# A change to a kernel

A Trainium2 kernel in raw Bass. Each change is traced through the code before it is run; then its result is given, and at the end why.

## The inputs

From the reference program:

~~~python
D_MODEL = 1024
BATCH = 1
SEQ = 1024
DEPTH = 4
DEC_BATCH = 1
DEC_SEQ = 32
PAST_LEN = 512
CHUNK = 64
N_MIXERS = 3
Q_BLOCK = 128
EPS = 1e-6
NEG = -1e30
MIX_W = D_MODEL
MEM_TOKENS = 256
MEM_HEADS = 4
MEM_HEAD_DIM = 64
MEM_W = MEM_HEADS * MEM_HEAD_DIM
BRANCH_W = MIX_W - MEM_W
GATE_W = MIX_W
A_HEADS = 12
A_HEAD_DIM = 64
A_BAND_CHUNKS = 8
A_PAST_ROWS = A_BAND_CHUNKS * CHUNK
A_REL_CLIP = 128
B_HEADS = 6
B_HEAD_DIM = 64
B_V_DIM = 2 * B_HEAD_DIM
C_HEADS = 12
C_NOPE = 64
C_ROPE = 32
C_V = 64
C_Q_LORA = 384
C_KV_LORA = 256
ROPE_BASE = 10000.0
N_A = (DEPTH + 2) // 3
N_B = (DEPTH + 1) // 3
N_C = DEPTH // 3
IN_A = 3 * A_HEADS * A_HEAD_DIM + MEM_W + GATE_W
IN_B = 2 * B_HEADS * 2 * B_HEAD_DIM + B_HEADS * B_V_DIM + MEM_W + GATE_W
IN_C = C_Q_LORA + C_KV_LORA + C_ROPE + MEM_W + GATE_W
kernel_name = "hybrid_chunk_stream_encoder_step"
~~~

The reference program's inputs, by name, type and shape:

~~~text
x_prompt: float32 [1, 1024, 1024]
x_sample: float32 [1, 32, 1024]
cache_a_k: float32 [2, 1, 512, 12, 64]
cache_a_v: float32 [2, 1, 512, 12, 64]
cache_b_k: float32 [1, 1, 512, 6, 2, 64]
cache_b_v: float32 [1, 1, 512, 6, 128]
cache_c_lat: float32 [1, 1, 512, 256]
cache_c_rope: float32 [1, 1, 512, 32]
cache_mem_k: float32 [4, 1, 256, 4, 64]
cache_mem_v: float32 [4, 1, 256, 4, 64]
mem_prompt: float32 [1, 256, 1024]
norm_g: float32 [4, 1024]
final_g: float32 [1024]
mem_norm_g: float32 [4, 1024]
w_mem_kv: float32 [4, 1024, 512]
w_out: float32 [4, 1024, 1024]
w_in_a: float32 [2, 1024, 3584]
rel_bias_a: float32 [2, 257, 12]
w_in_b: float32 [1, 1024, 3584]
lambda_b: float32 [1, 4, 64]
subln_g_b: float32 [1, 128]
w_in_c: float32 [1, 1024, 1952]
q_norm_g_c: float32 [1, 384]
kv_norm_g_c: float32 [1, 256]
w_uq_c: float32 [1, 384, 1152]
w_ukv_c: float32 [1, 256, 1536]
~~~

## The kernel

This version passes the check below. Parts that the changes do not touch are left out, as marked.

~~~python
import math
from contextlib import ExitStack
import numpy as np
import concourse.bass as bass
from concourse import mybir
F32 = mybir.dt.float32
F32R = mybir.dt.float32r
ALU = mybir.AluOpType
ACT = mybir.ActivationFunctionType
D = 1024
KT = D // 128
SEQ, DEC, PAST = 1024, 32, 512
TOK = SEQ + DEC
KEYS = TOK + PAST
MEMT = 256
CHUNK_TOK = TOK // 3
CHUNK_KEY = KEYS // 4
DEPTH, CHUNK = 4, 64
BAND = 640
EPS = 1e-6
NEG = -1e30
Q_LORA, KV_LORA, ROPE = 384, 256, 32
SCALE_64 = 64.0 ** -0.5
SCALE_C = 96.0 ** -0.5
KINDS = "ABCA"
LAM_INIT = 0.8 - 0.6 * math.exp(-0.3 * 1)
PASSES = ((0, 0), (0, 1), (1, 0))
PV_PASSES = ((0, 0), (1, 0), (0, 1))
G_NORM, G_FINAL, G_MEM, G_SUB, G_Q, G_KV = 0, 32, 40, 72, 73, 76
N_GAINS = 78
PROB = 4928
class Tile:
    def __init__(self, q0, rows, segs, bias0):
        self.q0, self.rows, self.segs, self.bias0 = q0, rows, segs, bias0
        self.width = segs[-1][1] + segs[-1][2]
class Chunk:
    def __init__(self, cells, rects, mults):
        self.cells, self.rects, self.mults = cells, rects, mults
class Unit:
    def __init__(self, job, g, tiles, chunks, q0, qn):
        self.job, self.g, self.tiles, self.chunks = job, g, tiles, chunks
        self.q0, self.qn = q0, qn
        self.size = 2 * sum(t.width for t in tiles)
        self.decoded = g == 4
class Job:
    def __init__(self, n, kind, layer, index, tile):
        self.n, self.kind, self.layer, self.index, self.tile = n, kind, layer, index, tile
        self.v_turned, self.sides = [], {}
        self.units = units_of(self)
class Side:
    def __init__(self, n, weight, k_tiles, what, a, cols, dst, job, chunk, chunks, bank):
        self.n, self.weight, self.k_tiles, self.what = n, weight, k_tiles, what
        self.a, self.cols, self.dst, self.job = a, cols, dst, job
        self.chunk, self.chunks, self.bank = chunk, chunks, bank
        self.before = None
def key_segments(first, count):
    return [(first + a, a, min(512, count - a)) for a in range(0, count, 512)]
def token_chunks(total, size):
    return [(a, min(size, total - a)) for a in range(0, total, size)]
def prompt_tiles(kind, g):
    tiles, spans = [], []
    for t in (2 * g, 2 * g + 1):
        if kind == "M":
            k0, count, bias0 = 0, MEMT, 0
        elif kind == "A":
            k0 = max(0, t - 4)
            count, bias0 = (t + 1 - k0) * 128, 128 * (4 - min(t, 4))
        else:
            k0, count, bias0 = 0, (t + 1) * 128, 128 * (7 - t)
        tiles.append(Tile(128 * t, 128, key_segments(128 * k0, count), bias0))
        spans.append((k0, k0 + count // 128))
    return tiles, spans
def prompt_chunks(kind, spans):
    both = [b for b in range(spans[0][0], spans[1][1]) if all(x <= b < y for x, y in spans)]
    alone = [[b for b in range(x, y) if b not in both] for x, y in spans]
    column = lambda b, t: 128 * (b - spans[t][0])
    chunks = []
    if kind == "B":
        listed = [(b, (0, 1)) for b in both] + [(b, (t,)) for t in range(2) for b in alone[t]]
        for c in range(0, len(listed), 2):
            cells, mults = [], []
            for i, (b, ts) in enumerate(listed[c:c + 2]):
                cells += [(0, t, b, 128, column(b, t), 256 * i + 128 * t) for t in ts]
                mults.append((0, b, 128, 256 * i + 128 * ts[0], 128 * ts[0], 128 * len(ts)))
            chunks.append((cells, mults))
    else:
        for b in both:
            cells = [(lane, t, b, 128, column(b, t), 256 * lane + 128 * t) for lane in range(2) for t in range(2)]
            chunks.append((cells, [(lane, b, 128, 256 * lane, 256 * lane, 256) for lane in range(2)]))
        while any(alone):
            own = [x.pop(0) if x else None for x in alone]
            cells, mults = [], []
            for lane in range(2):
                for t, b in enumerate(own):
                    if b is not None:
                        at = 256 * lane + 128 * t
                        cells.append((lane, t, b, 128, column(b, t), at))
                        mults.append((lane, b, 128, at, at, 128))
            chunks.append((cells, mults))
    out = []
    for cells, mults in chunks:
        rects = []
        for at in sorted(x[5] for x in cells):
            if rects and rects[-1][1] + rects[-1][2] == at:
                rects[-1] = (128, rects[-1][1], rects[-1][2] + 128)
            else:
                rects.append((128, at, 128))
        out.append(Chunk(cells, rects, mults))
    return out
def decoded_unit(job):
    kind = job.kind
    if kind == "M":
        segs, keys = [(MEMT, 0, MEMT)], [(2, 128), (3, 128)]
    else:
        segs, keys = [(TOK, 0, PAST), (SEQ, PAST, DEC)], [(8 + i, 128) for i in range(4)] + [(12, DEC)]
    full = sum(n == 128 for _, n in keys)
    lanes = 1 if kind == "B" else 2
    cells, mults = [], []
    for i, (b, n) in enumerate(keys):
        for lane in range(lanes):
            at = DEC * (full * lane + i) if n == 128 else DEC * (full * lanes + lane)
            cells.append((lane, 0, b, n, 128 * i, at))
            mults.append((lane, b, n, at, 256 * lane, DEC))
    rects = [(128, 0, DEC * full * lanes)]
    if len(keys) > full:
        rects.append((DEC, DEC * full * lanes, DEC * lanes))
    tiles = [Tile(SEQ, DEC, segs, 384 if kind == "B" else 0)]
    return Unit(job, 4, tiles, [Chunk(cells, rects, mults)], SEQ, DEC)
def units_of(job):
    out = []
    for g in (0, 1, 2, 3) if job.kind == "M" else (1, 2, 0, 3):
        tiles, spans = prompt_tiles(job.kind, g)
        out.append(Unit(job, g, tiles, prompt_chunks(job.kind, spans), 256 * g, 256))
    return out + [decoded_unit(job)]
V_TURNS = {"M": [(0, [0, 128, 256, 384], 128)]}
V_TURNS["A"] = V_TURNS["B"] = [(0, [0, 128, 256, 384], 128), (4, [512, 640, 768, 896], 128), (12, [SEQ], DEC)]
V_TURNS["C"] = V_TURNS["A"] + [(8, [TOK, TOK + 128, TOK + 256, TOK + 384], 128)]
THIRDS, QUARTERS, KEY_QUARTERS = (token_chunks(TOK, CHUNK_TOK), token_chunks(TOK, TOK // 4),
                                  token_chunks(KEYS, CHUNK_KEY))
OPERANDS = {
    "M": [("mq", KT, THIRDS)],
    "A": [("q", KT, THIRDS), ("k", KT, THIRDS), ("v", KT, THIRDS)],
    "C": [("uqe", 3, THIRDS), ("uqo", 3, QUARTERS), ("ck", 2, KEY_QUARTERS), ("cv", 2, KEY_QUARTERS)],
}
OPERANDS["B"] = OPERANDS["A"]
C_ORDER = [("uqe", 0), ("ck", 0), ("uqe", 1), ("uqe", 2), ("ck", 1), ("uqo", 0), ("uqo", 1), ("ck", 2), ("uqo", 2),
           ("ck", 3), ("uqo", 3), ("cv", 0), ("cv", 1), ("cv", 2), ("cv", 3)]
C_CONV = {1: [(0, 0)], 2: [(0, 1)], 3: [(0, 2)], 4: [(0, 3), (1, 0)], 5: [(1, 1)], 6: [(1, 2)], 7: [(1, 3)]}
LATENT_ORDER = (5, 0, 1, 2, 3, 4)
BESIDE_LAST = (1, 0, 2, 0, 0)
BESIDE_FIRST = (1, 1, 2, 2, 1)
BESIDE = {"M": (0, 1, 1, 0, 0), "A": (2, 1, 3, 2, 1), "B": (2, 1, 3, 2, 1), "C": (3, 4, 3, 4, 1)}
LATE_GATES = (3, 4, 5)
AHEAD = {"M": 1, "A": 0, "B": 0, "C": 0}
OUT_ORDER = {"C": (6, 7, 0, 1, 2, 3, 4, 5), "A": (6, 0, 1, 2, 3, 4, 5, 7)}
OUT_ORDER["B"] = OUT_ORDER["A"]
OUT_EARLY = {"C": (6,), "A": (6, 0, 1, 2, 3, 4, 5)}
OUT_EARLY["B"] = OUT_EARLY["A"]
OUT_POOL = (6, 0, 1, 2, 3)
OUT_PARTS = {"A": (0, 0, 0, 0, 2, 2, 1, 1, 2, 1), "B": (0, 0, 0, 0, 2, 1, 2, 1, 2, 1)}
OUT_FIRST = 3
TAILS = ((5, 7), (7,), (7,))
TAIL_SLOTS = {(0, 5): 0, (0, 7): 1, (1, 7): 2, (2, 7): 3}
class Plan:
    def __init__(self):
        self.order = []
        self.weights = []
        self.sides = []
        self.jobs = []
        self.n_units = self.n_turns = self.n_pairs = self.n_scores = self.n_phases = 0
        self.bank_held = {0: None, 1: None}
        self.score_bank = {0: None, 1: None}
        self.unit_before = self.unit_done = None
        self.stored = None
        self.last_job, self.last_mixer = {}, {}
        self.last_side = {}
        self.sum_turns = {}
        self.gated = {}
        self.latent = {}
    def phase(self, name, **more):
        more["before"] = dict(turns=self.n_turns, scores=self.n_scores, unit=self.unit_done,
                              side=self.sides[-1] if self.sides else None)
        self.order.append(("phase", self.n_phases, name, more))
        self.n_phases += 1
    def weight(self, source, index, k_tiles, late=False):
        n = len(self.weights)
        self.weights.append((source, index, k_tiles, late))
        return n
    def used(self, *weights):
        for w in weights:
            if w + 2 < len(self.weights) and not self.weights[w + 2][3]:
                self.split(w + 2)
    def split(self, n):
        self.order.append(("wsplit", n))
        if n + 2 < len(self.weights) and not self.weights[n + 2][3]:
            self.order.append(("wload", n + 2))
    def job(self, kind, layer, index, tile):
        j = Job(len(self.jobs), kind, layer, index, tile)
        j.before = self.jobs[-1] if self.jobs else None
        j.stored_before = self.stored
        if kind in "AB":
            self.stored = j
        self.last_job[layer] = j
        if kind != "M":
            self.last_mixer[layer] = j
        self.gated[layer, tile] = j.units[-1]
        self.jobs.append(j)
        for u in j.units:
            u.n = self.n_units
            self.n_units += 1
            u.before = self.unit_before
            self.unit_before = u
            at = 0 if u.n % 2 == 0 else PROB - u.size
            u.at = []
            for t in u.tiles:
                u.at.append((at, at + t.width))
                at += 2 * t.width
            assert u.before is None or u.size + u.before.size <= PROB
        return j
    def side(self, weight, k_tiles, what, a, cols, dst, job, chunk, chunks, bank):
        s = Side(len(self.sides), weight, k_tiles, what, a, cols, dst, job, chunk, chunks, bank)
        s.before, s.unit_before = self.bank_held[bank], self.unit_done
        self.bank_held[bank] = s
        self.sides.append(s)
        return s
    def operand_sides(self, job, bank_of):
        listed = [(what, kt, c, len(chunks), a, n) for what, kt, chunks in OPERANDS[job.kind]
                  for c, (a, n) in enumerate(chunks)]
        if job.kind == "C" and job.index:
            listed.sort(key=lambda x: C_ORDER.index((x[0], x[2])))
        out = []
        for what, kt, c, chunks, a, n in listed:
            s = self.side(job.operand_weights[what], kt, what, a, n, None, job, c, chunks, bank_of(len(out)))
            job.sides.setdefault(what, []).append(s)
            out.append(s)
        return out
    def out_sides(self, layer, weights):
        return [self.side(w, KT - len(TAILS[f]), "opart", a, cols, f, layer, c, 3, 1)
                for f, w in enumerate(weights) for c, (a, cols) in enumerate(THIRDS)]
    def part(self, s, part, parts):
        self.order.append(("part", s, part, parts))
        if s.what == "opart" and part == parts - 1 and s.chunk == s.chunks - 1:
            self.order.append(("tailcopy", s))
        if part == parts - 1 and s.chunk == s.chunks - 1 and s.what != "mem":
            if s.what in ("k", "v"):
                self.order.append((s.what + "store", s.job))
            self.last_side[s.weight] = s
            if s.what == "latent":
                self.latent[s.dst] = s
            self.used(s.weight)
    def scores(self, u, t):
        tile = u.tiles[t]
        n = self.n_scores
        self.n_scores += 1
        banks = (0, 1) if tile.width > 512 else (t % 2,)
        found = [self.score_bank[b] for b in banks if self.score_bank[b] is not None]
        for b in banks:
            self.score_bank[b] = n
        tile.n, tile.after, tile.at = n, max(found) if found else None, 512 * banks[0]
        self.order.append(("S", u, t))
    def times_v(self, u, c):
        if c == 0:
            u.o_before = self.bank_held[0]
            self.bank_held[0] = u
        self.order.append(("pv", u, c))
    def turn(self, u, c):
        u.chunks[c].a, u.chunks[c].p = self.n_turns, self.n_pairs
        self.n_turns += 1
        self.n_pairs += 1
        self.order.append(("turn", u, c))
    def v_turn(self, job, v):
        job.v_turned.append(self.n_turns)
        self.n_turns += 1
        self.order.append(("vt", job, v))
    def memory(self, layer, t):
        self.part(self.side(None, KT, "mem", 0, MEMT, 4 * layer + t, None, t, 4, t % 2), 0, 1)
    def sum_of_squares(self, u):
        u.sum_turn = self.n_turns
        self.sum_turns[self.n_turns] = u
        self.n_turns += 1
        self.order.append(("bsum", u))
    def stream(self, jobs, late=(), out=(), gates=()):
        order = self.order
        first = jobs[0]
        beside = {}
        for j, nxt in zip(jobs, jobs[1:]):
            count, ahead = BESIDE[nxt.kind], AHEAD[nxt.kind]
            if nxt.kind == "M" and j.kind != "M":
                count, ahead = BESIDE_LAST, 0
            if j.kind == "M" and nxt.kind in "AB":
                count, ahead = BESIDE_FIRST, 2
            ends = [ahead + sum(count[:i + 1]) for i in range(5)]
            for u, a, n in zip(j.units, [ahead] + ends, count):
                beside[u.n] = (nxt, a, n)
        units = [u for j in jobs for u in j.units]
        for t in range(2):
            self.scores(units[0], t)
        for v in range(len(V_TURNS[first.kind])):
            self.v_turn(first, v)
        if first.kind in "AB":
            order.append(("vconv", first))
        order += [("N", units[0], 0), ("N", units[0], 1)]
        listed = []
        ahead = 2 if out or gates else AHEAD[jobs[1].kind]
        if ahead:
            listed = self.operand_sides(jobs[1], lambda c: 1)
            listed += [self.side(w, KT, "lgate", a, cols, t, None, c, 3, 1)
                       for t, w in zip(LATE_GATES, gates) for c, (a, cols) in enumerate(THIRDS)]
            for s in listed[:ahead]:
                self.part(s, 0, 1)
        for i, u in enumerate(units):
            nxt = units[i + 1] if i + 1 < len(units) else None
            sides = []
            if u.n in beside:
                job, a, n = beside[u.n]
                if a == 0 and u is job.before.units[0]:
                    listed = self.operand_sides(job, lambda c: 1)
                sides = listed[a:a + n]
            if gates:
                sides = listed[ahead + i:ahead + i + 1]
            if late and u is jobs[-1].units[0]:
                order += [("wload", w) for w in late]
            if out and i >= len(units) - 10:
                count, at = OUT_PARTS[KINDS[u.job.layer]], i - len(units) + 10
                if at == 4:
                    parts_of_out = self.out_sides(u.job.layer, out)
                if at >= 4:
                    sides = parts_of_out[sum(count[:at]):sum(count[:at + 1])]
            self.unit(u, u.before if i else None, nxt, sides, jobs, out)
            if u.job is jobs[-1] and u is u.job.units[3] and u.job.kind == "C":
                order += [("ysplit", u.job.layer, k) for k in OUT_EARLY["C"]]
            if out and u is jobs[-1].units[0] and KINDS[u.job.layer] == "B":
                self.early_y(u.job.layer, (5,))
            if u is jobs[-1].units[2]:
                for w in late:
                    self.split(w)
        last = self.unit_done = units[-1]
        self.times_v(last, len(last.chunks) - 1)
        order += [("evac", last), ("emul", last)]
        if last.job.kind == "B":
            self.sum_of_squares(last)
            order.append(("bmul", last))
    def early_y(self, layer, tiles):
        for k in tiles:
            self.order.append(("ysplit", layer, k))
            if k < OUT_FIRST:
                self.order.append(("xreload", layer, k))
    def unit(self, u, prev, nxt, sides, jobs, out=()):
        order = self.order
        job, n = u.job, len(u.chunks)
        at = job.units.index(u)
        early = {}
        if out and job is jobs[-2]:
            early = {3: {2: (1,)}}.get(at, {})
        following = next((j for j in jobs if j.n == job.n + 1), None)
        parts = [[] for _ in range(n)]
        for i, s in enumerate(sides):
            if n == 2 and len(sides) == 3 and job.kind == "C":
                parts[i > 0].append((s, 0, 1))
                continue
            own = list(range(n))[n * i // len(sides):n * (i + 1) // len(sides)] or [n * i // len(sides)]
            for p, c in enumerate(own):
                parts[c].append((s, p, len(own)))
        two = nxt is not None and len(nxt.tiles) == 2
        turns = [] if job is jobs[0] else list(range(len(V_TURNS[job.kind])))
        after_b = prev is not None and prev.job.kind == "B"
        if at == 4 and following is not None:
            order.append(("bprep", following))
        narrow = two and max(t.width for t in nxt.tiles) <= 512
        late_scores = two and not narrow and nxt.job.kind == "C" and n > 1
        for c in range(n):
            if c == 0 and at == 0 and prev is not None:
                self.times_v(prev, len(prev.chunks) - 1)
            self.turn(u, c)
            if c == 1 and late_scores:
                self.scores(nxt, 1)
            if c == 0:
                if prev is not None:
                    if at:
                        self.times_v(prev, len(prev.chunks) - 1)
                    order.append(("evac", prev))
                if out and job is jobs[-2] and at >= 3:
                    self.early_y(job.layer, (6, 0) if at == 3 else (2, 3))
                if nxt is not None:
                    self.scores(nxt, 0)
                if narrow:
                    self.scores(nxt, 1)
                if prev is not None:
                    order.append(("emul", prev))
                if at == 0 and turns:
                    self.v_turn(job, 0)
                if at == 0 and following is not None:
                    order.append(("kload", following))
                if at == 3 and following is not None:
                    order.append(("bload", following))
                if n == 1 and nxt is not None and not (two and not narrow):
                    order += [("N", nxt, t) for t in range(len(nxt.tiles))]
                if out and job is jobs[-2] and at == 4:
                    self.early_y(job.layer, (4,))
                if out and job is jobs[-1] and at == 0 and KINDS[job.layer] == "A":
                    self.early_y(job.layer, (5,))
                if parts[0]:
                    self.part(*parts[0][0])
                if two and not narrow and not late_scores:
                    self.scores(nxt, 1)
                if n == 1 and two and not narrow:
                    order += [("N", nxt, t) for t in range(2)]
                if n > 1 and nxt is not None:
                    order.append(("N", nxt, 0))
                for x in parts[0][1:]:
                    self.part(*x)
                if at == 1 and job is not jobs[0] and job.kind in "AB":
                    order.append(("vconv", job))
            else:
                if c == 1 and two:
                    order.append(("N", nxt, 1))
                self.times_v(u, c - 1)
                if at == 3 and following is not None and following.kind == "C":
                    order += [("conv", following, part, [i]) for part, i in C_CONV.get(c, [])]
                elif at == 3 and following is not None and c in (1, 3 if n > 4 else 2):
                    order.append(("conv", following, 0 if c == 1 else 1, [0, 1]))
                for x in parts[c]:
                    self.part(*x)
            self.early_y(job.layer, early.get(c, ()))
            if after_b and c == min(1, n - 1):
                self.sum_of_squares(prev)
            if after_b and c == min(3, n - 1):
                order.append(("bmul", prev))
            if at == 0 and len(turns) > 1 and c == min(1, n - 1):
                self.v_turn(job, 1)
            if at == 1 and c < len(turns) - 2:
                self.v_turn(job, c + 2)
            if at == 1 and c == n - 1 and following is not None:
                order.append(("vload", following))
        if at == 3 and following is not None and n == 2:
            order.append(("conv", following, 1, [0, 1]))
def course():
    p = Plan()
    w8 = 16
    layers = []
    for layer, kind in enumerate(KINDS):
        x = dict(kind=kind)
        if kind == "C":
            tiles = [p.weight("w8", w8 + i, KT) for i in (0, 1, 2, 3, 8, 4, 9, 5, 6, 7)]
            x["gates"], x["mq"], x["late_gates"] = tiles[:4] + tiles[5:6], tiles[4:7:2], tiles[7:]
        else:
            tiles = [p.weight("w8", w8 + i, KT) for i in (0, 1, 2, 3, 4, 5, 6, 8, 7)]
            x["gates"], x["mq"] = tiles[:7] + tiles[8:9], tiles[7:8]
        w8 += 10
        if kind == "C":
            x["latents"] = [p.weight("w8", w8 + i, KT) for i in LATENT_ORDER]
            w8 += 6
            source = dict(uqe=("wc_q", 0, 3), uqo=("wc_q", 1, 3), ck=("wc_kv", 0, 2), cv=("wc_kv", 1, 2))
            x["pairs"] = [{what: p.weight(source[what][0], 2 * i + source[what][1], source[what][2])
                           for what in (("uqe", "ck", "uqo", "cv") if i else ("uqe", "uqo", "ck", "cv"))}
                          for i in range(6)]
        else:
            x["pairs"] = [{what: p.weight("w8", w8 + 3 * i + c, KT) for c, what in enumerate("qkv")}
                          for i in range(6)]
            x["mq"].append(p.weight("w8", w8 - 1, KT))
            w8 += 18
        x["out"] = [p.weight("w8", w8 + i, KT, late=kind == "C" and i < 2) for i in range(KT)]
        w8 += KT
        layers.append(x)
    p.phase("memload", layer=0)
    p.phase("xload")
    p.order += [("wload", 0), ("wload", 1)]
    p.phase("norm", what="mem")
    p.order.append(("xsquare", 0))
    for t in range(4):
        p.order += [("mnorm", 0, 2 * t), ("mnorm", 0, 2 * t + 1), ("msplit", 0, t)]
        if t < 3:
            p.order.append(("xsquare", t + 1))
    p.order.append(("xsquare", 4))
    p.split(0)
    p.order.append(("xsquare", 5))
    p.split(1)
    p.order.append(("xsquare", 6))
    p.memory(0, 0)
    p.order.append(("xsquare", 7))
    p.phase("norm", what="h", layer=0)
    ph = p.n_phases - 1
    p.memory(0, 1)
    p.memory(0, 2)
    p.order.append(("hhi", ph, 0))
    p.memory(0, 3)
    p.phase("memstore", layer=0)
    p.order += [("hhi", ph, k) for k in range(1, KT)]
    for layer, x in enumerate(layers):
        kind = x["kind"]
        memory = [p.job("M", layer, j, 6 + j) for j in range(2 if kind == "C" else 1)]
        mixers = [p.job(kind, layer, i, i) for i in range(6)]
        if kind != "C":
            memory.append(p.job("M", layer, 1, 7))
        for j, w in zip(memory, x["mq"]):
            j.operand_weights = dict(mq=w)
        for j, w in zip(mixers, x["pairs"]):
            j.operand_weights = w
        p.phase("operands", layer=layer, kind=kind)
        p.order += [("kload", memory[0]), ("vload", memory[0])]
        p.phase("pair", weights=x["gates"][:2], layer=layer)
        p.used(x["gates"][0])
        p.phase("pair_read", layer=layer)
        p.used(x["gates"][1])
        n = 0
        for t, w in enumerate(x["gates"][2:]):
            if t == len(x["gates"]) - 3:
                for s in p.operand_sides(memory[0], lambda c: (n + c) % 2):
                    p.part(s, 0, 1)
                n += 1
                p.order += [("bprep", memory[0]), ("conv", memory[0], 0, [0, 1]), ("conv", memory[0], 1, [0, 1])]
            for c, (a, cols) in enumerate(THIRDS):
                p.part(p.side(w, KT, "gate", a, cols, t, None, c, 3, n % 2), 0, 1)
                n += 1
        p.order.append(("exp_table", kind))
        if kind == "C":
            p.stream(memory, gates=x["late_gates"])
            p.order.append(("exp_table", "latents"))
            p.phase("latents", weights=x["latents"])
            n = 0
            for t, w in zip(LATENT_ORDER, x["latents"]):
                for c, (a, cols) in enumerate(THIRDS):
                    p.part(p.side(w, KT, "latent", a, cols, t, None, c, 3, n % 2), 0, 1)
                    n += 1
                    p.order += {(3, 0): [("csquare", "cq", 0), ("csquare", "cq", 1)],
                                (3, 1): [("csum", "cq", 0), ("csum", "cq", 1), ("csquare", "cq", 2)],
                                (3, 2): [("csum", "cq", 2), ("croot", "cq")] + [("cscale", "cq", k) for k in range(3)],
                                (4, 0): [("csquare", "lat", 0)],
                                (4, 1): [("csum", "lat", 0)]}.get((t, c), [])
                if t == 5:
                    p.phase("key_rope")
            p.order += [("chalves", "cq", k) for k in range(3)]
            p.order.append(("csquare", "lat", 1))
            p.phase("latent_cache")
            for i, s in enumerate(p.operand_sides(mixers[0], lambda c: c % 2)):
                p.part(s, 0, 1)
                if i == 0:
                    p.order += [("csum", "lat", 1), ("croot", "lat")]
                if i == 2:
                    p.order += [("cscale", "lat", 0), ("cscale", "lat", 1)]
                if i == 4:
                    p.order += [("chalves", "lat", 0), ("chalves", "lat", 1)]
                if i == 10:
                    p.order += [("bprep", mixers[0]), ("conv", mixers[0], 0, [0, 1, 2, 3])]
            p.order.append(("conv", mixers[0], 1, [0, 1, 2, 3]))
            p.stream(mixers, x["out"][:2])
        else:
            p.stream(memory[:1] + mixers + memory[1:], out=x["out"][:OUT_FIRST])
        if layer < DEPTH - 1:
            p.phase("memload", layer=layer + 1)
        first = 0 if kind == "C" else OUT_FIRST
        p.phase("out", layer=layer, weights=x["out"], first=first)
        p.order += [("square", layer, f) for f in range(min(first, 2))]
        p.used(*x["out"][first:first + 2])
        p.order += [("square", layer, f) for f in range(min(first, 2), first + 2)]
        if first and layer < DEPTH - 1:
            p.order += [("msplit", layer + 1, 0), ("mnorm", layer + 1, 0), ("mnorm", layer + 1, 1)]
        for f in range(first + 2, KT):
            p.order.append(("outtile", layer, f, x["out"][f]))
            p.used(x["out"][f])
            p.order.append(("square", layer, f))
            for t in {5: (1,), 6: (2, 3)}.get(f, ()) if first else (f - 2,):
                if t < 4 and layer < DEPTH - 1:
                    p.order += [("msplit", layer + 1, t), ("mnorm", layer + 1, 2 * t), ("mnorm", layer + 1, 2 * t + 1)]
        p.order.append(("outsum", layer, 0))
        if layer < DEPTH - 1:
            p.memory(layer + 1, 0)
        p.order.append(("outsum", layer, 1))
        if layer < DEPTH - 1:
            p.phase("norm", what="h", layer=layer + 1)
            ph = p.n_phases - 1
            for t in range(1, 4):
                p.memory(layer + 1, t)
                p.order.append(("hhi", ph, t - 1))
            p.phase("memstore", layer=layer + 1)
            p.order += [("hhi", ph, k) for k in range(3, KT)]
    p.phase("norm", what="final", layer=DEPTH)
    return p
class Signal:
    def __init__(self, sem):
        self.sem, self.value, self.final, self.values = sem, 0, 0, {}
    def mark(self, *key, by=1):
        self.value += by
        self.values[key] = self.value
        return self.sem
    def upto(self, *key):
        return self.sem, self.values.get(key, 0) if not self.final else self.values[key]
    def all(self):
        return self.sem, self.final
class Counting:
    def __getattr__(self, name):
        return self
    def __call__(self, *args, **more):
        return self
def encoder(nc, x_in, mem_in, w8, wc_q, wc_kv, gains_in, lambda_in, rel_in, kcache, vcache, lat_cache,
            rope_cache, memk_cache, memv_cache, ident_in, dist_in, cmask_in, rope_in, slope_in,
            y_out, k_a, v_a, k_b, v_b, lat_out, rope_out, memkv_out, x_scr, rstd_scr):
    ctx = ExitStack()
    place = [-(-nc.sbuf_base // 64) * 64]
    def sbuf(name, free, dtype=F32, at=None):
        size = 4 * int(np.prod(free))
        where = place[0] if at is None else at
        if at is None:
            place[0] += -(-size // 32) * 32
        return nc.alloc_sbuf_tensor_at(name, [128, *free], dtype, offset=where)
# ... lines 606 to 670 left out
    def halves_of_v(kind, rows, block, n):
        if kind == "B":
            return [split_v(v_flat[0:rows, 128 * (13 * x + block):128 * (13 * x + block + n)]) for x in range(2)]
        return v_hi[0:rows, block:block + n, :, 0:64], v_lo[0:rows, block:block + n]
# ... lines 675 to 679 left out
    s_ps = [ctx.enter_context(nc.psum_tensor(f"scores{i}", [128, 1024], F32)) for i in range(2)]
    t_ps = [ctx.enter_context(nc.psum_tensor(f"turned{i}", [128, 512], F32)) for i in range(2)]
    acc = [ctx.enter_context(nc.psum_tensor(f"acc{i}", [128, 512], F32)) for i in range(2)]
    pair_banks = [s_ps[i // 2][:, 512 * (i % 2):512 * (i % 2) + 512] for i in range(4)] + [t[:, :] for t in t_ps]
    signals = []
    def signal(name):
        signals.append(Signal(ctx.enter_context(nc.semaphore(name))))
        return signals[-1]
# ... lines 688 to 717 left out
    y_hi, y_lo, early_y_lo = signal("y_hi"), signal("y_lo"), signal("early_y_lo")
# ... lines 719 to 730 left out
    out_tile = {w: (m["layer"], f) for t in plan.order if t[0] == "phase" and t[2] == "out"
                for m in (t[3],) for f, w in enumerate(m["weights"]) if f >= m["first"]}
# ... lines 733 to 736 left out
    def norm_plan(what, layer):
        if what == "mem":
            return [mem_x[:, k, :] for k in range(KT)], D, [(0, MEMT)], []
        if what == "h":
            return [], D, THIRDS, [(y_sb[:, k, :], G_NORM + 8 * layer + k, h_v[:, 0, k, :], h_v[:, 1, k, :], None)
                                   for k in range(KT)]
        if what == "final":
            return [], D, THIRDS, [(y_sb[:, k, :], G_FINAL + k, None, None, y_out[k * 128:(k + 1) * 128, :])
                                   for k in range(KT)]
    def latent_steps(what):
        if what == "cq":
            return [(c_tile[k], G_Q + k, cq_v[:, 0, k, :], cq_v[:, 1, k, :]) for k in range(3)], Q_LORA
        return [(c_tile[3 + k], G_KV + k, lat_v[:, 0, k, 0:TOK], lat_v[:, 1, k, 0:TOK]) for k in range(2)], KV_LORA
    def norm_slot(n):
        return raw[n % 2][:, 0:TOK], 2
    def key_parts(job, part):
        if job.kind == "M":
            return (slice(0, 256), slice(0, 2 * MEMT)) if part == 0 else (slice(256, TOK), None)
        return (slice(0, 512), slice(0, 512)) if part == 0 else (slice(512, TOK), slice(512, KEYS))
# ... lines 756 to 769 left out
    def moving(s):
        if s.what == "mem":
            return lambda x, k: (mem_hi, mem_lo)[x][:, k, :]
        src = cq_v if s.what in ("uqe", "uqo") else lat_v if s.what in ("ck", "cv") else h_v
        return lambda x, k: src[:, x, k, s.a:s.a + s.cols]
    def stationary(s):
        if s.what == "mem":
            return mw_hi[:, s.dst % 4, :], mw_lo[:, s.dst % 4, :]
        return w_hi[:, s.weight % 2, :], w_lo[:, s.weight % 2, :]
    def y_lo_of(layer, k):
        if KINDS[layer] != "C" and k in OUT_POOL:
            return early_y_lo.upto(layer, k)
        return y_lo.upto(layer, k)
    def stat_at(u, t):
        return 4 * (u.n % 2) + 2 * t
    def sum_square(u, t):
        at = 32 + 2 * (u.n % 4) + t
        return stat[0:u.tiles[t].rows, at:at + 1]
    def last_turn(job):
        return job.v_turned[-1]
    def sync_program(sp):
# ... lines 791 to 795 left out
        for item in plan.order:
# ... lines 797 to 806 left out
            elif name == "phase":
                _, ph, what, more = item
                if what == "norm":
                    norm_key = ph
                    if more["what"] == "mem":
                        sp.wait_ge(*rooted.upto(ph))
                        sp.dma_start(rstd_scr, mem_rstd[:, :]).then_inc(rstd_stored.mark("mem", by=16), 16)
                    for n, step in enumerate(norm_plan(more["what"], more.get("layer", 0))[3]):
                        if step[4] is not None:
                            sp.wait_ge(*normed.upto(ph, n))
# ... lines 817 to 934 left out
    def scalar_program(act):
# ... lines 936 to 991 left out
        for item in plan.order:
# ... lines 993 to 1008 left out
            elif name == "phase":
                _, ph, what, more = item
                if what == "norm":
                    if more["what"] == "h":
                        h_steps = norm_plan("h", more["layer"])[3]
                    norm(ph, more["what"], more.get("layer", 0))
                elif what == "pair_read":
                    layer = more["layer"]
# ... lines 1017 to 1199 left out
    def vector_program(dve):
# ... lines 1201 to 1214 left out
        def low_half_of_y(layer, k):
            dve.wait_ge(*y_hi.upto(layer, k))
            dve.tensor_tensor(h_v[:, 1, k, :], y_sb[:, k, :], h_v[:, 0, k, :].bitcast(F32),
                              ALU.subtract).then_inc(y_lo.mark(layer, k), 1)
        def rotate(key, x, dst, tmp):
            dve.tensor_tensor(tmp[64:96], x[96:128], rope_v[96:128], ALU.mult)
            dve.tensor_tensor(dst[64:96], x[64:96], rope_v[64:96], ALU.mult).then_inc(rotated.mark(*key, 1), 1)
            dve.wait_ge(*rotated.upto(*key, 1))
            dve.tensor_tensor(dst[64:96], dst[64:96], tmp[64:96], ALU.add).then_inc(rotated.mark(*key, 2), 1)
        for item in plan.order:
            name = item[0]
            if name == "phase":
                _, ph, what, more = item
                if what == "norm":
                    norm_key = ph
                    kind = more["what"]
                    _, _, _, steps = norm_plan(kind, more.get("layer", 0))
                    if steps:
                        dve.wait_ge(*rooted.upto(ph))
# ... lines 1234 to 1337 left out
            elif name == "ysplit":
                _, layer, k = item
                if KINDS[layer] == "C" or k not in OUT_POOL:
                    low_half_of_y(layer, k)
            elif name == "mnorm":
# ... lines 1343 to 1392 left out
                    b0 = tile.bias0 + (BAND * lane if job.kind == "A" else 0)
# ... lines 1394 to 1469 left out
    def pool_program(pool):
# ... lines 1471 to 1473 left out
        for item in plan.order:
# ... lines 1475 to 1517 left out
            elif name == "ysplit":
                _, layer, k = item
                if KINDS[layer] != "C" and k in OUT_POOL:
                    pool.wait_ge(*y_hi.upto(layer, k))
                    pool.tensor_tensor(h_v[:, 1, k, :], y_sb[:, k, :], h_v[:, 0, k, :].bitcast(F32),
# ... lines 1523 to 1529 left out
    def tensor_program(pe):
# ... lines 1531 to 1533 left out
        def held_free(held):
            if isinstance(held, Side) and held.what == "opart":
                pe.wait_ge(*opart_added.upto(held.n))
            elif isinstance(held, Side) and held.what == "lgate":
                pe.wait_ge(*gate_made.upto(held.n))
            elif isinstance(held, Side):
                pe.wait_ge(*(side_turned if held.what in ("uqe", "uqo") else side_read).upto(held.n))
            elif held is not None:
                pe.wait_ge(*(o_gated if held.job.kind == "C" else o_read).upto(held.n))
        def turn_free(a):
            if a in plan.sum_turns:
                pe.wait_ge(*b_logged.upto(plan.sum_turns[a].n))
            elif a >= 0:
                pe.wait_ge(*turned_lo.upto(a))
        def sums(chunks, squares, first, last):
            for c, (a, n) in enumerate(chunks):
                ins = pe.matmul(pair_banks[c][:, 0:n], ones[:, :], squares[:, a:a + n], start=first, stop=last)
            return ins
# ... lines 1552 to 1573 left out
        for item in plan.order:
            name = item[0]
            if name == "phase":
                _, ph, what, more = item
                before = more.get("before")
                if what == "norm":
                    norms[more["what"]] = ph
                    tiles, _, chunks, _ = norm_plan(more["what"], more.get("layer", 0))
                    if tiles and before["scores"]:
                        pe.wait_ge(*scores_biased.upto(before["scores"] - 1, 1))
# ... lines 1584 to 1806 left out
def _feature_tiles(x):
    t, f = x.shape
    return x.T.reshape(f // 128, 128, t).transpose(1, 0, 2)
def _weight_tile(w, columns):
    k = w.shape[0] // 128
    return w[:, columns].reshape(k, 128, 128).transpose(1, 0, 2).reshape(128, k * 128)
# ... lines 1813 to 1829 left out
def kernel(**inputs):
# ... lines 1831 to 1838 left out
    for layer in range(DEPTH):
        w8 += [_weight_tile(a["w_mem_kv"][layer], cols(128 * t)) for t in range(4)]
    swapped = np.r_[ROPE // 2:ROPE, 0:ROPE // 2]
    for layer, kind in enumerate(KINDS):
# ... lines 1843 to 1884 left out
    for name in list(arrays):
        arrays[name] = np.ascontiguousarray(arrays[name])
        aps[name] = nc.dram_tensor(name, arrays[name].shape, F32, kind="ExternalInput").ap()
    for name, shape in outs.items():
        aps[name] = nc.dram_tensor(name, shape, F32, kind="ExternalOutput").ap()
    aps["x_scr"] = [nc.dram_tensor(f"x_scr{i}", (128, KT, TOK), F32, kind="Internal").ap() for i in range(DEPTH - 1)]
    aps["rstd_scr"] = nc.dram_tensor("rstd_scr", (128, MEMT), F32, kind="Internal").ap()
# ... lines 1892 to 1908 left out
~~~

## The check

Each version is built for the chip and then run in the instruction-level simulator with its race detector on. The run must end, and the outputs must be finite and agree with the reference within bounds. A version can fail by a data race, a semaphore race, a deadlock, NaN or inf, wrong values, a read of memory that it has not written, or a refusal by the build. The simulator fills memory that was never written with NaN and refuses most reads of bytes that still belong to an earlier tile.

## Change 1, to the kernel above

~~~diff
--- before.py
+++ after.py
@@ -147,7 +147,7 @@
            ("ck", 3), ("uqo", 3), ("cv", 0), ("cv", 1), ("cv", 2), ("cv", 3)]
 C_CONV = {1: [(0, 0)], 2: [(0, 1)], 3: [(0, 2)], 4: [(0, 3), (1, 0)], 5: [(1, 1)], 6: [(1, 2)], 7: [(1, 3)]}
 LATENT_ORDER = (5, 0, 1, 2, 3, 4)
-BESIDE_LAST = (1, 0, 2, 0, 0)
+BESIDE_LAST = (2, 1, 0, 0, 0)
 BESIDE_FIRST = (1, 1, 2, 2, 1)
 BESIDE = {"M": (0, 1, 1, 0, 0), "A": (2, 1, 3, 2, 1), "B": (2, 1, 3, 2, 1), "C": (3, 4, 3, 4, 1)}
 LATE_GATES = (3, 4, 5)
@@ -156,8 +156,8 @@
 OUT_ORDER["B"] = OUT_ORDER["A"]
 OUT_EARLY = {"C": (6,), "A": (6, 0, 1, 2, 3, 4, 5)}
 OUT_EARLY["B"] = OUT_EARLY["A"]
-OUT_POOL = (6, 0, 1, 2, 3)
-OUT_PARTS = {"A": (0, 0, 0, 0, 2, 2, 1, 1, 2, 1), "B": (0, 0, 0, 0, 2, 1, 2, 1, 2, 1)}
+OUT_POOL = (6, 0, 1, 2, 3, 4)
+OUT_PARTS = {"A": (0, 0, 0, 2, 1, 2, 1, 1, 1, 1), "B": (0, 0, 0, 1, 2, 0, 2, 1, 2, 1)}
 OUT_FIRST = 3
 TAILS = ((5, 7), (7,), (7,))
 TAIL_SLOTS = {(0, 5): 0, (0, 7): 1, (1, 7): 2, (2, 7): 3}
@@ -322,9 +322,9 @@
                 order += [("wload", w) for w in late]
             if out and i >= len(units) - 10:
                 count, at = OUT_PARTS[KINDS[u.job.layer]], i - len(units) + 10
-                if at == 4:
+                if at == 3:
                     parts_of_out = self.out_sides(u.job.layer, out)
-                if at >= 4:
+                if at >= 3:
                     sides = parts_of_out[sum(count[:at]):sum(count[:at + 1])]
             self.unit(u, u.before if i else None, nxt, sides, jobs, out)
             if u.job is jobs[-1] and u is u.job.units[3] and u.job.kind == "C":
@@ -351,7 +351,7 @@
         at = job.units.index(u)
         early = {}
         if out and job is jobs[-2]:
-            early = {3: {2: (1,)}}.get(at, {})
+            early = {1: {n - 1: (6,)}, 2: {n - 1: (1, 2)}}.get(at, {})
         following = next((j for j in jobs if j.n == job.n + 1), None)
         parts = [[] for _ in range(n)]
         for i, s in enumerate(sides):
@@ -379,8 +379,8 @@
                     if at:
                         self.times_v(prev, len(prev.chunks) - 1)
                     order.append(("evac", prev))
-                if out and job is jobs[-2] and at >= 3:
-                    self.early_y(job.layer, (6, 0) if at == 3 else (2, 3))
+                if out and job is jobs[-2] and at in (2, 3):
+                    self.early_y(job.layer, (0,) if at == 2 else (3, 4))
                 if nxt is not None:
                     self.scores(nxt, 0)
                 if narrow:
@@ -395,8 +395,6 @@
                     order.append(("bload", following))
                 if n == 1 and nxt is not None and not (two and not narrow):
                     order += [("N", nxt, t) for t in range(len(nxt.tiles))]
-                if out and job is jobs[-2] and at == 4:
-                    self.early_y(job.layer, (4,))
                 if out and job is jobs[-1] and at == 0 and KINDS[job.layer] == "A":
                     self.early_y(job.layer, (5,))
                 if parts[0]:
~~~

### Trace

1. The hunks, in order.
   - `BESIDE_LAST` moves the three `mq` sides of the last memory job (PSUM bank `acc[1]`).
   - `OUT_POOL` gains 4, so the low half of y tile 4 (`h_v[:, 1, 4, :]`) and its semaphore change engine. `OUT_PARTS` redistributes the nine `opart` sides.
   - The `stream` hunk creates `opart` sides at unit 3 of `jobs[-2]`, not unit 4.
   - The `early` hunk puts `ysplit` 6 in unit 1 and 1, 2 in unit 2.
   - The next hunk puts `ysplit` 0 in unit 2 and 3, 4 in unit 3. The last removes the old place of 4.

2. Which streams are reached? `early_y` and `OUT_PARTS` need `out`. Layers A and B call `p.stream(memory[:1] + mixers + memory[1:], out=...)`. Layer C calls `p.stream(mixers, x["out"][:2])`, whose second position is `late`, so `out` stays empty. `BESIDE_LAST` needs a non-M job followed by an M job, which C's streams never contain. Only A and B change. There `jobs[-2]` is mixer tile 5, `jobs[-1]` is memory tile 7, and `i - len(units) + 10` runs 0 to 4 on the first and 5 to 9 on the second.

3. Are all `mq` sides still issued? `THIRDS` gives 3. With ahead 0, `ends` is 2, 3, 3, 3, 3, so the pairs (a, n) are (0,2), (2,1), (3,0), (3,0), (3,0). Unit 0 takes `listed[0:2]`, unit 1 takes `listed[2:3]`. Unit 0's a is 0 and `u is job.before.units[0]` holds, so the list is made there. At 3 and 4 the override `sides = parts_of_out[...]` replaces an empty list. No `mq` side is lost; under the old counts the override would also have been safe, because unit 2 held the last.

4. Are all nine `opart` sides issued once? A: 2+1+2+1+1+1+1 = 9 from index 3; the slices are 0:2, 2:3, 3:5, 5:6, 6:7, 7:8, 8:9. B: 1+2+0+2+1+2+1 = 9; slices 0:1, 1:3, empty, 3:5, 5:6, 6:8, 8:9. The first four entries sum to the index-3 value alone, so slicing starts at 0. An empty `sides` leaves every `parts[c]` empty, and `if parts[0]:` guards the index.

5. Chunk counts. Units run g = 1, 2, 0, 3, decoded. For A: unit 0 has 4 chunks; unit 1 (t = 4, 5; spans (0,5), (1,6)) has 4+1 = 5; unit 2 (spans (0,1), (0,2)) has 2; unit 3 (spans (2,7), (3,8)) has 5. For B: 2, 3, 1, 4. The decoded unit has 1. `n` is assigned before `early`, so `{n - 1: (6,)}` is defined; B's unit 2 uses key 0, reached by `early.get(c, ())` at c = 0. All of 6, 0, 1, 2, 3, 4 are split exactly once.

6. `ysplit` overwrites `h_v[:, :, k, :]`, which `moving` also gives to q, k, v and `mq` sides. Can tile 6 be overwritten while an `mq` matmul still has to read it? In unit 1 one side spreads over all n chunks, so its last part sits at c = n-1. In the loop, `for x in parts[c]: self.part(*x)` precedes `self.early_y(job.layer, early.get(c, ()))`. Every later `h_v` reader in the stream is an `opart`, and the last mixer's q, k, v ran beside the job before it. The plan order is therefore right, with no slack.

7. Plan order is not completion order across engines. The high half's wait lies in left-out lines of `scalar_program`. Printed lines show `low_half_of_y` and the Pool branch waiting `y_hi.upto(layer, k)`, so both low halves chain on the high half. The plan records `last_job[layer]`, which is the last memory job holding `sides["mq"]`, exactly what a keyed wait would need; whether it is used for that is not visible. A keyed wait follows the moved side, and nothing printed shows reliance on the old distance.

8. Is y ready for each early split? Tile 4's last gating is `evac` of the previous job's last unit, placed in unit 0 of `jobs[-2]`; in B `bmul` comes at c = min(3, n-1) = 1 of unit 0. Splits of 3 and 4 are in unit 3 and those of 6, 0, 1, 2 start in unit 1. All are later in the plan than their producers.

9. Tile 4 on Pool: do producer and consumer still use one key? DVE runs `low_half_of_y` only for `KINDS[layer] == "C" or k not in OUT_POOL`; Pool runs the complement. `y_lo_of` tests the same set and returns `early_y_lo.upto(layer, k)`. The Pool operation reads SBUF `y_sb` and `h_v` and writes SBUF, so the Trainium skill's PSUM page, which bars GpSimd from PSUM, is not offended. Its cross-core hazard concerns partitions written by other cores; this is elementwise on the same partitions, and each k is distinct bytes. The visible Pool line ends before its increment (pool_program is partly left out).

10. Are y tiles split before their `opart`? `TAILS[0]` drops 5 and 7, so f = 0 needs 6, 0, 1, 2, 3, 4. In unit 3, c = 0, `early_y((3, 4))` is appended before `self.part(*parts[0][0])`. A: two sides over 5 chunks give chunks [0,1] and [2,3,4]. B: one side over 4. Both start after the last needed split.

11. f = 1 also needs tile 5. In A, index 5 now holds f1c0 as the first side, at c = 0 of the memory job's unit 0. There the order is `evac`, scores, `emul` of the previous unit, `early_y(job.layer, (5,))`, then `parts[0]`. The split precedes the part. In B tile 5 is split after that whole unit, since `bmul` is inside it; B's count at 5 is 0 and f1c0 comes at index 6. Had A's split come after the part, PE would wait on a later item; the printed order rules that out.

12. Weights. With the last `mq` weight called m, out tiles are m+1, m+2, m+3. `used(v)` with v = m-1 emits `wsplit` m+1 before `jobs[-2]` begins. `used(m)`, now at unit 1, emits `wsplit` m+2. `used(m+1)` after f0c2 (index 4) emits `wsplit` m+3, needed by f = 2 at index 7 in A or B's later place. Slots alternate `s.weight % 2`, and each split follows the last side on that slot. `tailcopy` is appended before `used`, so tails are copied ahead of the overwrite in plan order.

13. Bank `acc[1]`: `side` sets `before` from `bank_held[1]` at creation. The `mq` sides are created at unit 0 and issued by unit 1; `opart` sides are created at unit 3 and issued in list order. `held_free` waits `side_read` of the last `mq`, then `opart_added` of each predecessor. Creation order equals issue order, so no bank collision opens.

14. `xreload` follows each split of k < 3: 0 at unit 2 start, 1 and 2 at its end, all before f0 at unit 3. Its wait is left out, but `y_lo_of` for 0, 1, 2 is unchanged. Sync meets it after the earlier `kload`/`vload` and before `bload`; each awaited item is earlier in the plan, so no cycle is visible.

15. Weighing: the moves are matched pairwise (`mq` finishes before tile 6 is split; B gets a zero where tile 5 is late). The riskiest new access is the high-half write into `h_v` tile 6 straight after the last `mq` part. The line that closes it in the plan is `self.early_y(job.layer, early.get(c, ()))` after the parts loop; the engine wait itself is unseen, so a data race is the leading alternative. The forecast is a pass.

Verdict before the run: it passes the check (chance of passing: 82 in 100).

### Result

The version passed the check. It also gave the right result on a Trainium2 chip.

## Why change 1 passed

A near version failed with a data race:

~~~text
RaceCondition: Single-core race (core 0)
WRITE(h_split_49) without proper synchronization with prior op READ(h_split_49) which is PE instruction #3923, but this WRITE is only synchronized with PE instructions through #3901.
Prior Instruction I-17054 :  PE Matmult out=[dt.float32@acc1_set:[[512, 128], [1, 352]]] in=[dt.float32r@h_split_49_set+15488:[[16896, 128], [1, 352]], dt.float32r@w_hi_52_set+1792:[[2048, 128], [1, 128]]] start_tensor_calc=False stop_tensor_calc=False tile_size=(128, 128) tile_position=(0, 0) 
[cut]
~~~

From that version to this one:

~~~diff
--- before.py
+++ after.py
@@ -157,6 +157,6 @@
 OUT_EARLY = {"C": (6,), "A": (6, 0, 1, 2, 3, 4, 5)}
 OUT_EARLY["B"] = OUT_EARLY["A"]
-OUT_POOL = (6, 0, 1, 2, 3)
-OUT_PARTS = {"A": (0, 0, 0, 0, 2, 2, 1, 1, 2, 1), "B": (0, 0, 0, 0, 2, 1, 2, 1, 2, 1)}
+OUT_POOL = (6, 0, 1, 2, 3, 4)
+OUT_PARTS = {"A": (0, 0, 0, 2, 1, 2, 1, 1, 1, 1), "B": (0, 0, 0, 1, 2, 0, 2, 1, 2, 1)}
 OUT_FIRST = 3
 TAILS = ((5, 7), (7,), (7,))
@@ -323,7 +323,7 @@
             if out and i >= len(units) - 10:
                 count, at = OUT_PARTS[KINDS[u.job.layer]], i - len(units) + 10
-                if at == 4:
+                if at == 3:
                     parts_of_out = self.out_sides(u.job.layer, out)
-                if at >= 4:
+                if at >= 3:
                     sides = parts_of_out[sum(count[:at]):sum(count[:at + 1])]
             self.unit(u, u.before if i else None, nxt, sides, jobs, out)
@@ -352,5 +352,5 @@
         early = {}
         if out and job is jobs[-2]:
-            early = {1: {2: (6,)}, 2: {0: (1,)}, 3: {2: (4,)}}.get(at, {})
+            early = {1: {n - 1: (6,)}, 2: {n - 1: (1, 2)}}.get(at, {})
         following = next((j for j in jobs if j.n == job.n + 1), None)
         parts = [[] for _ in range(n)]
@@ -381,5 +381,5 @@
                     order.append(("evac", prev))
                 if out and job is jobs[-2] and at in (2, 3):
-                    self.early_y(job.layer, (0,) if at == 2 else (2, 3))
+                    self.early_y(job.layer, (0,) if at == 2 else (3, 4))
                 if nxt is not None:
                     self.scores(nxt, 0)
~~~

The easiest place to break is unit 1 of `jobs[-2]`. With `BESIDE_LAST = (2, 1, 0, 0, 0)` the last `mq` side runs there, and as the only side its parts fill every chunk. Its matmuls read all eight tiles of `h_v`, and `ysplit` of tile 6 overwrites one of them. This version keys that split to `{n - 1: (6,)}`, and `self.part(*x)` comes before `self.early_y(job.layer, early.get(c, ()))`. The plan therefore places the split after the last part.

The near version had `1: {2: (6,)}`. In kind B unit 1 has 3 chunks, so 2 is already n - 1. In kind A it has 5, so the parts of chunks 3 and 4 came after the split.

The message fits. With rows of 1056 elements, offset 15488 is 14 * 1056 + 704: low half, tile 6, third chunk of the tokens. `w_hi` offset 1792 is slot 1 plus 768, again tile 6, and the output is `acc1`. The write was ordered only through PE #3901, while the read is #3923. The writer is not printed; it is likely the Pool subtract into `h_v[:, 1, 6, :]`. The rule comes from the message: a write needs synchronization with the earlier read. What orders the split after PE is in left-out lines.

The trace in hindsight. Step 6 decided it: the last part sits at c = n-1 and the split follows it in the plan; step 5's count of 5 chunks for A against 3 for B shows why a fixed index would not do. Step 7 rested on left-out lines. Its guess at a wait keyed to the last memory job's `mq` sides is not borne out by the near run, where the write was ordered only through #3901 and missed a read at #3923; placement in the plan matters. Steps 9 and 14 also leaned on unseen increments and waits. The pass settles in the simulator the race that step 15 left open, and the chip run gave the right result; which left-out wait orders the write is still not shown.

To carry over. When an in-place overwrite of a matmul operand is moved earlier in a plan, check that it follows the last part of the last reader for every unit size, here 5 chunks in A and 3 in B, instead of at a fixed chunk index.
